# A change to a kernel

A Trainium2 kernel in raw Bass. Each change is traced through the code before it is run; then its result is given, and at the end why.

## The inputs

From the reference program:

~~~python
D_MODEL = 1024
BATCH = 1
SEQ = 512
DEPTH = 1
DEC_BATCH = 8
DEC_SEQ = 1
PAST_LEN = 4096
PAGE_SIZE = 128
HEAD_SIZE = 64
C_RWKV = D_MODEL // 2
N_RWKV_HEADS = C_RWKV // HEAD_SIZE
D_DECAY_LORA = 64
D_ICLR_LORA = 64
D_GATE_LORA = 128
GN_EPS = 64e-5
C_CONV = D_MODEL // 2
CONV_WIDTH = 31
N_MEM = 256
N_XHEADS = 4
XHEAD_DIM = D_MODEL // N_XHEADS
D_FF = -(-8 * D_MODEL // (3 * 256)) * 256
W_RWKV = 3 * C_RWKV + D_DECAY_LORA + D_ICLR_LORA + D_GATE_LORA
W_IN = W_RWKV + 2 * C_CONV + 2 * D_MODEL
NORM_EPS = 1e-6
LN_EPS = 1e-5
kernel_name = "rwkv7_conformer_gated_hybrid_step"
~~~

The reference program's inputs, by name, type and shape:

~~~text
x_prompt: float32 [1, 512, 1024]
x_sample: float32 [8, 1, 1024]
mem_prompt: float32 [1, 256, 1024]
state_rwkv: float32 [1, 8, 8, 64, 64]
state_shift: float32 [1, 8, 1792]
state_conv: float32 [1, 8, 30, 512]
cache_mem_k: float32 [1, 8, 256, 4, 256]
cache_mem_v: float32 [1, 8, 256, 4, 256]
w_in: float32 [1, 1024, 4864]
tshift_mu: float32 [1, 1792]
decay_w0: float32 [1, 512]
decay_w2: float32 [1, 64, 512]
iclr_a0: float32 [1, 512]
iclr_a2: float32 [1, 64, 512]
gate_g2: float32 [1, 128, 512]
k_k: float32 [1, 512]
k_a: float32 [1, 512]
r_k: float32 [1, 8, 64]
lnx_g: float32 [1, 512]
lnx_b: float32 [1, 512]
w_out_rwkv: float32 [1, 512, 1024]
glu_b: float32 [1, 1024]
conv_w: float32 [1, 31, 512]
conv_b: float32 [1, 512]
conv_ln_g: float32 [1, 512]
conv_ln_b: float32 [1, 512]
w_pw: float32 [1, 512, 1024]
b_pw: float32 [1, 1024]
merge_gate_b: float32 [1, 2048]
w_out: float32 [1, 1024, 1024]
g_mix_pre: float32 [1, 1024]
g_mix_post: float32 [1, 1024]
g_mem: float32 [1, 1024]
w_q: float32 [1, 1024, 1024]
w_k: float32 [1, 1024, 1024]
w_v: float32 [1, 1024, 1024]
w_o_x: float32 [1, 1024, 1024]
g_x_pre: float32 [1, 1024]
g_x_post: float32 [1, 1024]
g_ffn_pre: float32 [1, 1024]
g_ffn_post: float32 [1, 1024]
w_gate_up: float32 [1, 1024, 5632]
w_down: float32 [1, 2816, 1024]
~~~

## The kernel

This version passes the check below. Parts that the changes do not touch are left out, as marked.

~~~python
import concourse.bass as bass
from concourse import mybir
F32 = mybir.dt.float32
F32R = mybir.dt.float32r
ALU = mybir.AluOpType
ACT = mybir.ActivationFunctionType
AX = mybir.AxisListType
P = 128
D = 1024
KT = D // P
T = 512
B = 8
NT = T + B
HALF = NT // 2
C = 512
NP = C // P
# ... lines 17 to 20 left out
TAPS = 31
MEM = 256
CACHE_SLOTS = 11
XH, XHD = 4, D // 4
# ... lines 25 to 30 left out
VECTORS = [("decay_w0", 4), ("iclr_a0", 4), ("k_k", 4), ("k_a", 4), ("r_k", 4), ("lnx_g", 4), ("lnx_b", 4),
# ... lines 32 to 35 left out
B_GB = 30
B_K = 38
B_V = 46
B_MIX = 54
B_OUT = 70
# ... lines 41 to 61 left out
RAW_SLOTS = 4
# ... lines 63 to 65 left out
STEPS = [(name, q, e) for name, e in STEP_ENGINES for q in range(2)]
# ... lines 67 to 81 left out
def hybrid_step_kernel(nc, A, O):
    (y_prompt, y_sample, o_rwkv_p, o_shift_p, o_conv_p, o_memk, o_memv, o_rwkv_s, o_shift_s, o_conv_s) = O
# ... lines 84 to 86 left out
    cursor = [(nc.sbuf_base + 63) // 64 * 64]
    def buf(name, shape, dt=F32):
        size = 4
        for n in shape[1:]:
            size *= n
        t = nc.alloc_sbuf_tensor_at(name, shape, dt, offset=cursor[0])
        cursor[0] += (size + 31) // 32 * 32
        assert cursor[0] <= nc.sbuf_usable_end, (name, cursor[0])
        return t
# ... lines 96 to 103 left out
    eps = buf("eps", [P, 4])
    eps_copy = buf("eps_copy", [P, 4])
    prm = buf("prm", [P, 3, P])
    rs = buf("rs", [P, NT])
    w_raw = buf("w_raw", [P, RAW_SLOTS, KT, P])
    w_hi = buf("w_hi", [P, 2, KT, P], F32R)
    w_lo = buf("w_lo", [P, 2, KT, P], F32R)
    h_hi = buf("h_hi", [P, KT, NT], F32R)
    h_lo = buf("h_lo", [P, KT, NT], F32R)
    shared = cursor[0]
    gate_a = buf("gate_a", [P, KT, NT])
    y_fm = buf("y_fm", [P, NP, NT])
    bonus = buf("bonus", [P, NP, NT])
    g_fm = buf("g_fm", [P, NP, NT])
    conv_y = buf("conv_y", [P, NP, NT])
# ... lines 119 to 124 left out
    pair_base = cursor[0]
# ... lines 126 to 155 left out
    cursor[0] = shared
# ... lines 157 to 166 left out
    assert cursor[0] <= pair_base
    cursor[0] = pair_base
    gate_b = buf("gate_b", [P, KT, NT])
    kt = buf("kt", [P, KT, MEM])
    v_tok = buf("v_tok", [P, 2, D])
    attn_base = cursor[0]
# ... lines 173 to 178 stand in the diff
    vs_v = buf("vs_v", [P, HS // 2])
    vs_sa = buf("vs_sa", [P, HS // 2])
    vs_y = buf("vs_y", [P, HS // 2])
    vs_dot = buf("vs_dot", [P, 2])
    y_rows = buf("y_rows", [B, C])
    ln_tmp = buf("ln_tmp", [P, NT])
    ln_mu = buf("ln_mu", [P, NT])
    k_base = cursor[0]
# ... lines 187 to 192 stand in the diff
    vt = buf("vt", [B, 6, C])
    win_rows = buf("win_rows", [120, 2, C])
    cursor[0] = shared
    x_res = buf("x_res", [P, KT, NT])
    y_buf = buf("y_buf", [P, KT, NT])
    sq_acc = buf("sq_acc", [P, NT])
    sq_tmp = buf("sq_tmp", [P, 2, NT])
    stream_end = cursor[0]
    sc = buf("sc", [P, 2, B * XH])
    prob_s = buf("prob_s", [B * XH // 2, MEM])
# ... lines 203 to 211 left out
    cursor[0] = attn_base
    cache = buf("cache", [P, CACHE_SLOTS, D])
    q_bc = buf("q_bc", [P, 2, D])
    cursor[0] = attn_base
# ... lines 216 to 220 left out
    cursor[0] = pair_base
# ... lines 222 to 224 left out
    cursor[0] = pair_base + 4 * KT * NT
# ... lines 226 to 228 left out
    cursor[0] = attn_base
# ... lines 230 to 233 left out
    cursor[0] = stream_end
    f_hi = buf("f_hi", [P, FT, NT], F32R)
    assert cursor[0] <= attn_base
    cursor[0] = attn_base
# ... lines 238 to 240 left out
    cursor[0] = stream_end
    y_tok = buf("y_tok", [P, T // P, D])
    ys_tok = buf("ys_tok", [B, D])
    ps = nc.alloc_psum_tensor("ps", [P, 8, 512], F32)
    def sem(name):
        return nc.alloc_semaphore(name)
    w_landed = [sem(f"w_landed{i}") for i in range(RAW_SLOTS)]
    w_hi_ready, w_lo_ready, block_done = sem("w_hi_ready"), sem("w_lo_ready"), sem("block_done")
    out_taken = [sem("out_taken0"), sem("out_taken1")]
# ... lines 250 to 259 left out
    class Norm:
        squares, stats, rsqrt, scaled, hi, lo = (norm_squares, norm_stats, norm_rsqrt, norm_scaled, norm_hi, norm_lo)
        def __init__(self, turn):
            self.turn, self.tiles, self.split = turn - 1, KT * (turn - 1), KT * turn
    n_mix, n_mem = Norm(0), Norm(1)
    act_chain, dve_chain = sem("act_chain"), sem("dve_chain")
    counts = {"a": 0, "v": 0}
    def link_a(ins, n=1):
        ins.then_inc(act_chain, 1)
        counts["a"] += 1
        nc.scalar.wait_ge(act_chain, counts["a"])
    def link_v(ins):
        ins.then_inc(dve_chain, 1)
        counts["v"] += 1
        nc.vector.wait_ge(dve_chain, counts["v"])
# ... lines 275 to 280 left out
    def prm_col(name, i):
        at = 0
        for n, rows in VECTORS:
            if n == name:
                return prm[:, 1, at + i:at + i + 1]
            at += rows
    def mu_col(tile):
        return prm[:, 2, tile:tile + 1]
    def two(ap):
        return ap.rearrange("p (a b) -> p a b", a=2)
# ... lines 291 to 296 stand in the diff
            elif b < B_O:
                n, slots = b % 2, ((wx_hi, wx_lo),)
            else:
                n, slots = (b - B_O) % 6, ((wx_hi, wx_lo), (w_hi, w_lo), (wz_hi, wz_lo))
            hi, lo = slots[n // 2]
# ... lines 302 to 307 stand in the diff
            return finished(b - 4)
        if B_O <= b < B_O + 2:
            return finished(b - 2)
        if B_O + 2 <= b < B_O + 4:
            return finished(b - 6)
        if B_SKEW[0] <= b < B_PLAIN:
            return b - 5
        return b - 1
    def probs(h):
        rows = y_buf[:, 2 * h:2 * h + 2].rearrange("p k n -> p (k n)")[:, 0:T // P * MEM]
        return rows.rearrange("p (t m) -> p t m", m=MEM)
    def piece(pe, b, h, x_hi, x_lo, ks, x_ready=None, taken=None):
        hi, lo = weights(b)
        t = int(b >= B_O)
        for k in ks:
            if k == 0:
                pe.wait_ge(w_lo_ready, b + 1)
                if taken is not None:
                    pe.wait_ge(*taken)
# ... lines 327 to 331 left out
        if ks[-1] == KT - 1:
            mm.then_inc(block_done if h else a_done, 1)
    def dense(pe, b, s, x_hi, x_lo, kts=KT, k0=0, x0=0, width=HALF, parts=2, first=True, last=True,
              taken=None, x_ready=None, more=0):
        hi, lo = weights(b)
        pe.wait_ge(w_lo_ready, b + 1 + more)
        if taken is not None:
            pe.wait_ge(out_taken[s], taken)
        for k in range(k0, k0 + kts):
            if x_ready is not None:
                pe.wait_ge(x_ready[0], x_ready[1] + k + 1)
            for n, (w, x) in enumerate(((hi, x_hi), (hi, x_lo), (lo, x_hi))):
                for a in range(parts):
                    mm = nc.tensor.matmul(ps[:, 2 * s + a, 0:width], w[:, k, :],
                                          x[:, x0 + k, a * width:(a + 1) * width],
                                          start=(first and k == 0 and n == 0),
                                          stop=(last and k == block_kts(b) - 1 and n == 2))
        if k0 + kts == block_kts(b):
            mm.then_inc(block_done, 1)
    def wide_rows(slot):
# ... lines 352 to 365 stand in the diff
        if B_MIX <= b < B_OUT:
            return KT // 2
        return DOWN_KT[(b - B_DOWN) % 3] if b >= B_DOWN else KT
    def split_hi(b, more=0, more4=0):
        nc.scalar.wait_ge(w_landed[b % RAW_SLOTS], 16 * (b // RAW_SLOTS + 1) + 16 * more4)
        if freed(b) is not None:
            nc.scalar.wait_ge(block_done, freed(b) + more)
        kts = block_kts(b)
        nc.scalar.activation(weights(b)[0][:, 0:kts], w_raw[:, b % RAW_SLOTS, 0:kts], ACT.Copy).then_inc(w_hi_ready, 1)
    def pe_stats(norm, src, mean, tiles, width=HALF, parts=2):
# ... lines 376 to 382 left out
    def log_exp_table():
        nc.scalar.preload_act_table_set("natural_log_exp_and_others")
    def act_rsqrt(norm, out, src, eps_col):
        log_exp_table()
        nc.scalar.wait_ge(norm.stats, norm.turn + 1)
        link_a(nc.scalar.activation(out, src, ACT.Ln, bias=eps_col))
        nc.scalar.activation(out, out, ACT.Exp, scale=-0.5).then_inc(norm.rsqrt, 1)
    def act_split(norm, src, hi, tiles=KT):
        for k in range(tiles):
            nc.scalar.wait_ge(norm.scaled, norm.tiles + k + 1)
            nc.scalar.activation(hi[:, k], src[:, k], ACT.Copy).then_inc(norm.hi, 1)
    def dve_scale_split(norm, x, scale, gain, tmp, lo, hi, tiles=KT):
        nc.vector.wait_ge(norm.rsqrt, norm.turn + 1)
        for k in range(tiles + 1):
# ... lines 397 to 399 left out
            if k:
                nc.vector.wait_ge(norm.hi, norm.split + k)
                nc.vector.tensor_tensor(lo[:, k - 1], tmp[:, k - 1], hi[:, k - 1].bitcast(F32), ALU.subtract
                                        ).then_inc(norm.lo, 1)
# ... lines 404 to 429 left out
    attn_exp, attn_max, conv_hi, conv_lo = sem("attn_exp"), sem("attn_max"), sem("conv_hi"), sem("conv_lo")
    conv_ready, conv_scaled, conv_silu, f_hi_ready = sem("conv_ready"), sem("conv_scaled"), sem("conv_silu"), sem("f_hi_ready")
    f_lo_ready, gn_centred, gn_mean_mm = sem("f_lo_ready"), sem("gn_centred"), sem("gn_mean_mm")
    gn_rsqrt, gn_scaled, gn_squares, gn_var_mm = sem("gn_rsqrt"), sem("gn_scaled"), sem("gn_squares"), sem("gn_var_mm")
    k_tok_ready, k_used, ln_centred, ln_mean = sem("k_tok_ready"), sem("k_used"), sem("ln_centred"), sem("ln_mean")
    ln_rsqrt, ln_squares, ln_var, mem_back = sem("ln_rsqrt"), sem("ln_squares"), sem("ln_var"), sem("mem_back")
    mem_landed, mem_stored, mem_taken, mem_turned = sem("mem_landed"), sem("mem_stored"), sem("mem_taken"), sem("mem_turned")
    merged, mixed_hi, mixed_lo, o_hi = sem("merged"), sem("mixed_hi"), sem("mixed_lo"), sem("o_hi")
# ... lines 438 to 440 left out
    rwkv_hi, rwkv_lo, rwkv_made = sem("rwkv_hi"), sem("rwkv_lo"), sem("rwkv_made")
    sc_turned, score_mm, shift_taken = sem("sc_turned"), sem("score_mm"), sem("shift_taken")
    ss_landed, ss_stored, state_stored, state_taken = sem("ss_landed"), sem("ss_stored"), sem("state_stored"), sem("state_taken")
# ... lines 444 to 446 left out
    win_taken, ss_made = sem("win_taken"), sem("ss_made")
    x2_landed, x2_taken_a, x2_taken_v, x2_turned = sem("x2_landed"), sem("x2_taken_a"), sem("x2_taken_v"), sem("x2_turned")
    y_landed, y_ready, y_turn_a, y_turn_v = sem("y_landed"), sem("y_ready"), sem("y_turn_a"), sem("y_turn_v")
    y_turned, y_turns, ys_made, ys_stored = sem("y_turned"), sem("y_turns"), sem("ys_made"), sem("ys_stored")
# ... lines 451 to 455 left out
    with nc.Block() as block:
        @block.sync
        def _(sp):
            def load(b, src, more=0, kts=KT):
                if not (isinstance(b, int) and b < RAW_SLOTS):
                    sp.wait_ge(w_lo_ready, b - RAW_SLOTS + 1 + more)
                sp.dma_start(w_raw[:, b % RAW_SLOTS, 0:kts], src).then_inc(w_landed[b % RAW_SLOTS], 16)
# ... lines 463 to 484 left out
            sp.dma_start(o_conv_s[0][:, 0:TAPS - 2, :], A["state_conv"][0][:, 1:TAPS - 1, :]).then_inc(state_stored, 16)
# ... lines 486 to 491 left out
            for a in range(2):
                for u in range(4):
                    b = B_V + 4 * a + u
                    sp.wait_ge(w_lo_ready, b - RAW_SLOTS + 1)
                    sp.dma_start(wide_rows(w_raw[:, b % RAW_SLOTS]),
                                 weight_view("w_v")[:, 2 * u:2 * u + 2, 512 * a:512 * (a + 1)]
                                 ).then_inc(w_landed[b % RAW_SLOTS], 16)
            with sp.Fori(0, KT // 2) as i:
                for u in range(4):
                    name = ("w_pw", "w_out_rwkv")[u % 2]
                    load(B_MIX + u, weight_view(name)[:, :, bass.ds(i * (2 * P) + P * (u // 2), P)],
                         more=4 * i, kts=KT // 2)
            for m in range(KT):
                load(B_OUT + m, weight_view("w_out")[:, :, P * m:P * m + P])
            def load_cache(t):
# ... lines 507 to 510 left out
                if t == 5:
                    sp.wait_ge(block_done, finished(B_Q + 1))
# ... lines 513 to 550 left out
            sp.dma_start(o_conv_s[0][:, TAPS - 2, :], glu_out[:, :]).then_inc(state_stored, 16)
# ... lines 552 to 560 left out
            with sp.Fori(0, KT // 4) as i:
                for u in range(12):
                    kts, k0 = DOWN_KT[u % 3], sum(DOWN_KT[:u % 3])
                    load(B_DOWN + u, weight_view("w_down")[:, k0:k0 + kts, bass.ds(i * (4 * P) + P * (u // 3), P)],
                         more=12 * i, kts=kts)
# ... lines 566 to 573 left out
            sp.wait_ge(ss_stored, 16)
        @block.gpsimd
        def _(pool):
# ... lines 577 to 583 left out
            for j, v in enumerate((NORM_EPS, GN_EPS, LN_EPS, LN_HALF)):
                pool.memset(eps[:, j:j + 1], v).then_inc(consts_made, 1)
# ... lines 586 to 605 left out
            def split_lo(b, more=0):
                pool.wait_ge(w_hi_ready, b + 1 + more)
                kts = block_kts(b)
                hi, lo = weights(b)
                pool.tensor_tensor(lo[:, 0:kts], w_raw[:, b % RAW_SLOTS, 0:kts], hi[:, 0:kts].bitcast(F32),
                                   ALU.subtract).then_inc(w_lo_ready, 1)
            pool.wait_ge(consts_made, N_CONSTS)
            split_lo(0)
            split_lo(1)
            def split_lows(b0, end):
                with pool.Fori(0, (end - b0) // RAW_SLOTS) as i:
                    for u in range(RAW_SLOTS):
                        split_lo(b0 + u, more=RAW_SLOTS * i)
                for b in range(end - (end - b0) % RAW_SLOTS, end):
                    split_lo(b)
            def add_branch(post):
# ... lines 622 to 628 stand in the diff
            for b in range(B_O + 6, B_UP + 8):
                split_lo(b)
            split_lows(B_UP + 8, B_DOWN - 2)
            for b in range(B_DOWN - 2, N_BLOCKS):
                split_lo(b)
            add_branch(p_ffn)
        @block.tensor
        def _(pe):
# ... lines 637 to 686 left out
            pe.wait_ge(n_mix.lo, n_mix.split + 2)
            dense(pe, 0, 0, h_hi, h_lo, x_ready=(n_mix.lo, n_mix.split))
            pe.wait_ge(prm_landed, 16 * (len(VECTORS) + 2))
# ... lines 690 to 704 left out
            def step(p, k):
                name, q, _ = STEPS[k]
# ... lines 707 to 906 left out
            pe.wait_ge(conv_ready, 1)
# ... lines 908 to 915 left out
            def conv_var(c):
                pe.wait_ge(ln_squares, c + 1)
                if c == 0:
                    pe.wait_ge(n_mem.rsqrt, n_mem.turn + 1)
                for a in range(2):
                    mm = small(ps[:, 6 + a, 0:HALF], conv_mean[:, :], ln_buf(c)[:, a * HALF:(a + 1) * HALF],
                               start=(c == 0), stop=(c == NP - 1))
                mm.then_inc(ln_var, 1)
            def head_stat(j, src, matrix, done):
                for a in range(2):
                    mm = small(ps[:, 4 + 2 * (j % 2) + a, 0:HALF], matrix, src[:, a * HALF:(a + 1) * HALF])
                mm.then_inc(done, 1)
# ... lines 928 to 933 stand in the diff
                head_stat(j, y_fm[:, j], head_mean[:, :], gn_mean_mm)
            def gn_var(j):
                pe.wait_ge(gn_squares, j + 1)
                head_stat(j, ln_buf(j), head_mean[:, :], gn_var_mm)
            def key_block(m):
                b = B_K + m
                dense(pe, b, b % 2, m_hi, m_lo, width=MEM, parts=1, taken=b // 2, x_ready=(n_mem.lo, n_mem.split) if m == 0 else None)
            key_block(0)
# ... lines 942 to 973 stand in the diff
                    at = KT * m + k
                    mm = tr(ps[:, 4 + at // 4, P * (at % 4):P * (at % 4) + P], kt[:, k, P * m:P * m + P], ident[:, :])
            mm.then_inc(mem_back, 1)
            pe.wait_ge(conv_lo, NP)
            pe.wait_ge(rwkv_lo, NP)
            with pe.Fori(0, KT // 2) as i:
                for u in range(4):
                    b = B_MIX + u
                    dense(pe, b, b % 2, h_hi, h_lo, kts=KT // 2, x0=NP * (u % 2), taken=b // 2 + 2 * i, more=4 * i)
# ... lines 983 to 1001 left out
            def rest_b(t, b0, free):
                for m in range(2, KT):
                    b = b0 + m
                    taken = (out_taken[b % 2], b // 2)
# ... lines 1006 to 1142 left out
            def o_piece(m, h, ks=every, x_ready=None):
                b = B_O + m
                taken = (out_taken[b % 2], b // 2) if h else (a_taken, 11 + m) if m >= 2 else None
# ... lines 1146 to 1205 left out
        def _(act):
# ... lines 1207 to 1212 left out
            def row_roots(cols):
                link_a(go(x_stat[:, cols], x_stat[:, cols], ACT.Ln, scale=1.0 / D, bias=eps[:, 0:1]))
                go(x_stat[:, cols], x_stat[:, cols], ACT.Exp, scale=-0.5).then_inc(x_rsqrt, 1)
# ... lines 1216 to 1225 left out
            go(x_tok[:, 2], x_tok[:, 2], ACT.Copy, scale=x_stat[:, 3:4]).then_inc(x_scaled_a, 1)
            go(x_tok[:, 3, D // 2:D], x_tok[:, 3, D // 2:D], ACT.Copy, scale=x_stat[:, 4:5]).then_inc(x_scaled_a, 1)
# ... lines 1228 to 1230 left out
            for k in range(KT):
                act.wait_ge(x_turned, 3 + k)
                go(h_hi[:, k, 0:T], ps[:, k, :], ACT.Copy, scale=mix_gain[:, k:k + 1]).then_inc(n_mix.hi, 1)
# ... lines 1234 to 1240 left out
            def tile_out(b, j, tile):
                act.wait_ge(block_done, b + 1)
                go(two(p_ext[:, j, 1:1 + NT]), out_view(b % 2), ACT.Copy).then_inc(out_taken[b % 2], 1)
# ... lines 1244 to 1255 left out
            def gate_out(b, dst, col):
                act.wait_ge(block_done, b + 1)
                go(two(dst), out_view(b % 2), ACT.Sigmoid, bias=col).then_inc(out_taken[b % 2], 1)
# ... lines 1259 to 1283 left out
            def decays(p):
# ... lines 1285 to 1287 left out
                go(two(sig[:, :]), ps[:, 6:8, 0:HALF], ACT.Sigmoid, bias=prm_col("decay_w0", p)).then_inc(lora_taken, 1)
                act.wait_ge(lora_mm, 5 * p + 2)
                go(two(iclr[:, :]), ps[:, 6:8, 0:HALF], ACT.Sigmoid, bias=prm_col("iclr_a0", p)).then_inc(lora_taken, 1)
            def key_squares_and_gate(p):
                act.wait_ge(xs_ready, p + 1)
                go(tmp1[:, :], xs[:, 1], ACT.Square, scale=prm_col("k_k", p)).then_inc(kk_squares, 1)
                act.wait_ge(lora_mm, 5 * p + 3)
                go(two(g_fm[:, p]), ps[:, 6:8, 0:HALF], ACT.Copy).then_inc(lora_taken, 1)
# ... lines 1296 to 1301 left out
            def exponentials(p):
                act.wait_ge(kk_max, p + 1)
                link_a(go(kkn[:, :], kkn[:, :], ACT.Ln, scale=LN_SCALE))
                go(kkn[:, :], kkn[:, :], ACT.Exp, scale=-0.5, bias=eps[:, 3:4]).then_inc(kk_rsqrt, 1)
# ... lines 1306 to 1309 left out
                go(cum[:, :], cum[:, :], ACT.Exp, scale=-DECAY).then_inc(decays_ready, 1)
# ... lines 1311 to 1371 left out
            for g in range(2):
                act.dma_start(vs[g:P:2, 0:5, :], vec_scratch[0:5].rearrange("v b (h j) -> (b h) v j", j=HS)
                              ).then_inc(ss_landed, 16)
            act.dma_start(vs_v[:, :], vec_scratch[5].rearrange("b (h i) -> (b h) i", i=HS // 2)).then_inc(ss_landed, 16)
            act.wait_ge(mem_turned, 1)
            go(mem_fm[:, :, :], ps[:, 4:8, :].rearrange("p b (k n) -> p (b k) n", k=2), ACT.Copy).then_inc(mem_taken, 1)
            act.wait_ge(mem_taken, 1)
            act.wait_ge(state_kept, NP)
            for k in range(KT):
# ... lines 1381 to 1394 stand in the diff
                act.wait_ge(ln_centred, c + 1)
                if c >= 2:
                    act.wait_ge(ln_var, c - 1)
                go(ln_buf(c), conv_y[:, c], ACT.Square).then_inc(ln_squares, 1)
            def key_out(m):
# ... lines 1400 to 1428 stand in the diff
            def gn_root(j):
                if j == 0:
                    log_exp_table()
# ... lines 1432 to 1483 stand in the diff
            act.wait_ge(merged, KT)
            go(h_hi[:, :, 0:B], gate_b[:, :, T:NT], ACT.Copy).then_inc(mixed_hi, 1)
            for m in range(KT):
                go(h_hi[:, m, B:NT], gate_b[:, m, 0:T], ACT.Copy).then_inc(mixed_hi, 1)
            act.wait_ge(mixed_lo, KT)
            def post_square(post, o, done, m):
                act.wait_ge(block_done, done)
                if m >= 2:
                    act.wait_ge(post.added, post.tiles + m - 1)
                go(two(sq_tmp[:, m % 2]), out_view(o % 2), ACT.Square).then_inc(post.squares, 1)
            def half_view(b, h):
                return ps[:, 2 * (b % 2) + h, 0:TOK_N[int(b >= B_O)][h]]
            def branch_piece(t, b, m, h):
                n = piece_no(t, m, h)
                act.wait_ge(*((a_done, 13 + m if t else m - 1) if h == 0 else (block_done, b + 1)))
                if n >= 2:
                    act.wait_ge(post_added, n - 1)
                if h is None:
                    go(two(sq_tmp[:, n % 2]), out_view(b % 2), ACT.Square).then_inc(post_squares, 1)
                    go(two(y_buf[:, m]), out_view(b % 2), ACT.Copy).then_inc(out_taken[b % 2], 1)
# ... lines 1504 to 1506 left out
            def half_root(q):
# ... lines 1508 to 1510 left out
                go(mean, mean, ACT.Exp, scale=-0.5).then_inc(post_rsqrt, 1)
            def next_root(q):
# ... lines 1513 to 1515 left out
                go(mean, mean, ACT.Exp, scale=-0.5).then_inc(norm_rsqrt, 1)
# ... lines 1517 to 1520 left out
            def next_highs(q, ks):
                for k in ks:
                    act.wait_ge(norm_scaled, KT * (q + 1) + k + 1)
                    go(h_hi[:, k, TOK[q // 2][q % 2]], ps[:, 4 + k % 2, 0:TOK_N[q // 2][q % 2]], ACT.Copy).then_inc(norm_hi, 1)
            def query_out(m, h):
                b = B_Q + m
                act.wait_ge(*((a_done, 6 + m + 1) if h == 0 else (block_done, finished(b))))
                if h is None:
                    go(two(y_buf[:, m]), out_view(b % 2), ACT.Copy).then_inc(out_taken[b % 2], 1)
# ... lines 1530 to 1535 stand in the diff
            branch_piece(0, B_OUT, 0, None)
            split_hi(B_OUT + 5)
            split_hi(B_OUT + 6)
            branch_piece(0, B_OUT + 1, 1, None)
            split_hi(B_OUT + 7)
            branch_piece(0, B_OUT + 2, 2, 0)
            branch_piece(0, B_OUT + 3, 3, 0)
# ... lines 1543 to 1590 left out
            def exps(h):
                act.wait_ge(attn_max, h + 1)
                for t in range(T // P):
                    j = 4 * h + t
                    go(probs(h)[:, t], ps[:, 4 + 2 * (h % 2) + t // 2, MEM * (t % 2):MEM * (t % 2 + 1)], ACT.Exp,
                       scale=XHD ** -0.5, bias=stat[:, 0, j:j + 1], accum_out=stat[:, 1, j:j + 1]).then_inc(attn_exp, 1)
# ... lines 1597 to 1601 left out
            def o_high(h):
                act.wait_ge(weighed, h + 1)
                go(h_hi[:, 2 * h:2 * h + 2, B:NT], ps[:, 4:6, :] if h == 2 else ps[:, 2:4, :], ACT.Copy).then_inc(o_hi, 1)
# ... lines 1605 to 1675 left out
            def gate_piece(j, h):
                b = B_UP + 2 * j
                if h == 0:
# ... lines 1679 to 1681 left out
                    go(silu[:, TOK[1][0]], half_view(b, 0), ACT.Silu).then_inc(a_taken, 1)
                else:
                    if j:
                        act.wait_ge(out_taken[1], B_UP // 2 + j)
                    act.wait_ge(block_done, b + 1)
                    if h:
                        go(silu[:, TOK[1][1]], half_view(b, 1), ACT.Silu).then_inc(out_taken[0], 1)
                    else:
                        go(two(silu[:, :]), out_view(0), ACT.Silu).then_inc(out_taken[0], 1)
# ... lines 1691 to 1739 left out
        def _(dve):
            V = nc.vector
            stt, tt, ts = V.scalar_tensor_tensor, V.tensor_tensor, V.tensor_scalar
# ... lines 1743 to 1802 left out
            def step_out(p, k):
# ... lines 1804 to 1807 left out
                if name == "chain":
                    tt(s_all[:, q + 1, :], ps[:, 4, 0:HS], h_add[:, q, :], ALU.add).then_inc(step_v, 1)
# ... lines 1810 to 1841 left out
            def sum_decays(p):
                dve.wait_ge(lora_taken, 3 * p + 1)
                link_v(V.tensor_tensor_scan(cum[:, :], scan_mask[:, :], sig[:, 0:T], 0.0, ALU.mult, ALU.add))
                tt(sig[:, 0:T], cum[:, :], sig[:, 0:T], ALU.subtract).then_inc(cum_ready, 1)
            def key_rows(p):
# ... lines 1847 to 1850 left out
                stt(tmp2[:, :], xs[:, 0], prm_col("r_k", p), kh[:, :], ALU.mult, ALU.mult).then_inc(rk_ready, 1)
            def key_norm(p):
                dve.wait_ge(lora_mm, 5 * p + 4)
                ts(two(kkn[:, :]), ps[:, 6:8, 0:HALF], 1e-24, None, ALU.max).then_inc(kk_max, 1)
# ... lines 1855 to 1858 left out
            def bonus_rows(p):
                dve.wait_ge(lora_mm, 5 * p + 5)
                tt(two(bonus[:, p]), ps[:, 6:8, 0:HALF], two(xs[:, 2]), ALU.mult).then_inc(bonus_taken, 1)
# ... lines 1862 to 1876 left out
            def glu_rows(p):
                b0 = first_block(p)
                dve.wait_ge(block_done, b0 + 2)
                dve.wait_ge(out_taken[b0 % 2], b0 // 2 + 1)
                stt(two(glu[:, TAPS - 1:TAPS - 1 + NT]), out_view((b0 + 1) % 2), prm_col("glu_b", p), two(glu_sig[:, :]),
                    ALU.add, ALU.mult).then_inc(out_taken[(b0 + 1) % 2], 1)
# ... lines 1883 to 1885 left out
                V.tensor_copy(eps_copy[:, :], eps[:, :]).then_inc(val_taken, 1)
# ... lines 1887 to 1951 left out
            ins.then_inc(conv_ready, 1)
            def over_i(ap):
                return ap.unsqueeze(1).to_broadcast([P, HS // 2, HS])
            def over_j(ap):
                return ap.unsqueeze(2).to_broadcast([P, HS // 2, HS])
            dve.wait_ge(ss_landed, 64)
            tt(vs[:, 5, :], vs[:, 4, :], vs[:, 0, :], ALU.mult)
            link_v(tt(ss_tmp[:, :, :], ss[:, :, :], over_i(vs[:, 2, :]), ALU.mult))
            link_v(V.tensor_reduce(vs_sa[:, :], ss_tmp[:, :, :], AX.X, ALU.add))
            link_v(tt(ss_tmp[:, :, :], ss[:, :, :], over_i(vs[:, 5, :]), ALU.mult))
            link_v(V.tensor_reduce(vs_y[:, :], ss_tmp[:, :, :], AX.X, ALU.add))
            link_v(tt(ss_tmp[:, 0, :], vs[:, 3, :], vs[:, 0, :], ALU.mult))
            link_v(tt(ss_tmp[:, 1, :], vs[:, 1, :], vs[:, 0, :], ALU.mult))
            link_v(V.tensor_reduce(vs_dot[:, :], ss_tmp[:, 0:2, :], AX.X, ALU.add))
            link_v(stt(vs_y[:, :], vs_sa[:, :], vs_dot[:, 0:1], vs_y[:, :], ALU.mult, ALU.add))
            stt(vs_y[:, :], vs_v[:, :], vs_dot[:, 1:2], vs_y[:, :], ALU.mult, ALU.add).then_inc(ys_made, 1)
            dve_scale_split(n_mem, mem_fm, rs[:, 0:MEM], "g_mem", v_fm, m_lo, m_hi)
# ... lines 1969 to 1984 stand in the diff
                    dve.wait_ge(y_ready, 1)
                tt(two(y_fm[:, j]), two(y_fm[:, j]), ps[:, 4 + 2 * (j % 2):6 + 2 * (j % 2), 0:HALF], ALU.subtract
                   ).then_inc(gn_centred, 1)
            def gn_scale(j):
                dve.wait_ge(gn_rsqrt, j + 1)
                dve.wait_ge(gn_centred, j + 1)
                stt(y_fm[:, j], y_fm[:, j], prm_col("lnx_g", j), ln_buf(j), ALU.mult, ALU.mult).then_inc(gn_scaled, 1)
# ... lines 1992 to 2027 stand in the diff
            for m in range(KT):
                dve.wait_ge(mixed_hi, m + 2)
                tt(h_lo[:, m, B:NT], gate_b[:, m, 0:T], h_hi[:, m, B:NT].bitcast(F32), ALU.subtract).then_inc(mixed_lo, 1)
            def post_take(post, o, m):
                dve.wait_ge(post.squares, post.tiles + m + 1)
                V.tensor_copy(two(y_buf[:, m]), out_view(o % 2)).then_inc(out_taken[o % 2], 1)
                if m:
                    dve.wait_ge(post.added, post.tiles + m)
                    ins = tt(sq_acc[:, :], sq_acc[:, :], sq_tmp[:, m % 2], ALU.add)
# ... lines 2037 to 2039 left out
            def post_add(post, gain):
                dve.wait_ge(post.rsqrt, post.turn + 1)
                dve.wait_ge(out_taken[0], post.taken)
                dve.wait_ge(out_taken[1], post.taken)
                for k in range(KT):
                    scaled = stt(y_buf[:, k], y_buf[:, k], prm_col(gain, k), rs[:, :], ALU.mult, ALU.mult)
                    if k % 2:
                        link_v(scaled)
                        tt(x_res[:, k], x_res[:, k], y_buf[:, k], ALU.add).then_inc(post.x_ready, 1)
# ... lines 2049 to 2074 left out
            def next_split(q, ks, gain):
# ... lines 2076 to 2079 left out
                for k0 in ks[::2]:
# ... lines 2081 to 2085 left out
                    for k in (k0, k0 + 1):
                        dve.wait_ge(norm_hi, KT * (q + 2) + k + 1)
                        tt(h_lo[:, k, cols], ps[:, 4 + k % 2, 0:width], h_hi[:, k, cols].bitcast(F32),
                           ALU.subtract).then_inc(norm_lo, 1)
# ... lines 2090 to 2135 left out
            def o_low(h):
                dve.wait_ge(o_hi, h + 1)
                tt(h_lo[:, 2 * h:2 * h + 2, B:NT], ps[:, 4:6, :] if h == 2 else ps[:, 2:4, :], h_hi[:, 2 * h:2 * h + 2, B:NT].bitcast(F32), ALU.subtract
                   ).then_inc(o_lo, 1)
            def sample_scores(b):
                dve.wait_ge(q_landed[b % 2], 16 * (b // 2 + 1))
                for m in range(2):
                    t = 2 * b + m
                    dve.wait_ge(cache_landed[t % CACHE_SLOTS], 16 * (t // CACHE_SLOTS + 1))
                    for h in range(XH):
                        keys = cache[:, t % CACHE_SLOTS, XHD * h:XHD * (h + 1)]
                        ins = V.tensor_tensor_reduce(keys, keys, q_bc[:, b % 2, XHD * h:XHD * (h + 1)], 1.0, 0.0,
# ... lines 2148 to 2158 stand in the diff
                ts(stat_s[:, g, 0:1], stat_s[:, g, 0:1], XHD ** -0.5, None, ALU.mult).then_inc(attn_max, 1)
            def sample_norm(g):
                dve.wait_ge(attn_exp, 4 * XH + g + 1)
                link_v(V.reciprocal(stat_s[:, g, 1:2], stat_s[:, g, 1:2]))
                ts(prob_s[:, :], prob_s[:, :], stat_s[:, g, 1:2], None, ALU.mult).then_inc(prob_s_ready, 1)
# ... lines 2164 to 2213 left out
            def up_piece(j, h):
# ... lines 2215 to 2218 left out
                else:
                    dve.wait_ge(block_done, b + 1)
# ... lines 2221 to 2223 left out
            def f_low(j):
                dve.wait_ge(out_taken[1], B_UP // 2 + j + 1)
                dve.wait_ge(f_hi_ready, j + 1)
                tt(f_lo[:, j], y_buf[:, j], f_hi[:, j].bitcast(F32), ALU.subtract).then_inc(f_lo_ready, 1)
# ... lines 2228 to 2237 left out
            def up_block(j, more=0):
                b = B_UP + 2 * j + 1
                dve.wait_ge(block_done, b + 1 + 2 * more)
                dve.wait_ge(out_taken[0], B_UP // 2 + j + 1 + more)
                dve.wait_ge(f_lo_ready, j + more)
                tt(two(f_tmp[:, j % 2]), out_view(1), two(silu[:, :]), ALU.mult).then_inc(out_taken[1], 1)
                dve.wait_ge(out_taken[1], B_UP // 2 + j + 1 + more)
                dve.wait_ge(f_hi_ready, j + 1 + more)
                at = bass.ds(j + more, 1) if not isinstance(more, int) else slice(j, j + 1)
                tt(f_lo[:, at].rearrange("p o n -> p (o n)"), f_tmp[:, j % 2],
                   f_hi[:, at].rearrange("p o n -> p (o n)").bitcast(F32), ALU.subtract).then_inc(f_lo_ready, 1)
# ... lines 2249 to 2277 left out
~~~

## The check

Each version is built for the chip and then run in the instruction-level simulator with its race detector on. The run must end, and the outputs must be finite and agree with the reference within bounds. A version can fail by a data race, a semaphore race, a deadlock, NaN or inf, wrong values, a read of memory that it has not written, or a refusal by the build. The simulator fills memory that was never written with NaN and refuses most reads of bytes that still belong to an earlier tile.

## Change 1, to the kernel above

~~~diff
--- before.py
+++ after.py
@@ -173,6 +173,7 @@
     m_hi = buf("m_hi", [P, KT, MEM], F32R)
     m_lo = buf("m_lo", [P, KT, MEM], F32R)
     win = buf("win", [P, NP, B, TAPS])
+    cursor[0] += 4 * (KT * P - NP * B * TAPS)
     ss = buf("ss", [P, HS // 2, HS])
     ss_tmp = buf("ss_tmp", [P, HS // 2, HS])
     vs = buf("vs", [P, 6, HS])
@@ -187,6 +188,13 @@
     v_fm = buf("v_fm", [P, KT, MEM])
     cursor[0] = k_base
     k_tok = buf("k_tok", [P, 2, D])
+    cursor[0] = k_base
+    sx_hi = buf("sx_hi", [P, KT, P], F32R)
+    sx_lo = buf("sx_lo", [P, KT, P], F32R)
+    cursor[0] = pair_base + 4 * KT * NT + 4 * KT // 2 * MEM
+    kx_hi = buf("kx_hi", [P, KT, P], F32R)
+    cursor[0] = attn_base + 2 * 4 * KT * MEM
+    kx_lo = buf("kx_lo", [P, KT, P], F32R)
     cursor[0] = pair_base + 4 * KT * NT
     mem_tok = buf("mem_tok", [P, 2, D])
     mem_fm = buf("mem_fm", [P, KT, MEM])
@@ -291,6 +299,11 @@
     def out_view(s):
         return ps[:, 2 * s:2 * s + 2, 0:HALF]
     def weights(b):
+        if b == B_K:
+            return kx_hi[:, :], kx_lo[:, :]
+        if B_K < b < B_MIX:
+            n = (b - B_K - 1) % 3
+            return (sx_hi[:, :], sx_lo[:, :]) if n == 2 else (w_hi[:, n], w_lo[:, n])
         if B_SKEW[0] <= b < B_PLAIN:
             if b < B_O - 2:
                 n, slots = (b - B_SKEW[0]) % 6, ((wy_hi, wy_lo), (wx_hi, wx_lo), (w_hi, w_lo))
@@ -302,6 +315,10 @@
             return hi[:, n % 2], lo[:, n % 2]
         return w_hi[:, b % 2], w_lo[:, b % 2]
     def freed(b):
+        if b in (B_K, B_K + 3):
+            return None
+        if B_K < b < B_MIX + 2:
+            return b - 2
         if b < 2 or B_SKEW[0] <= b < B_SKEW[0] + 4 or B_O + 4 <= b < B_O + 6:
             return None
         if B_O - 2 <= b < B_O:
@@ -352,14 +369,15 @@
         return slot.rearrange("p k c -> p (k c)").rearrange("p (k c) -> p k c", k=2)
     def dense_values(pe, a, u):
         b = B_V + 4 * a + u
+        hi, lo = weights(b)
         pe.wait_ge(w_lo_ready, b + 1)
         if u == 0:
             pe.wait_ge(out_taken[a], B_V // 2)
         for kk in range(2):
             k = 2 * u + kk
-            for n, (w, x) in enumerate(((w_hi, m_hi), (w_lo, m_hi), (w_hi, m_lo))):
+            for n, (w, x) in enumerate(((hi, m_hi), (lo, m_hi), (hi, m_lo))):
                 for m in range(2):
-                    mm = nc.tensor.matmul(ps[:, 2 * a + m, :], x[:, k, P * m:P * (m + 1)], wide_rows(w[:, b % 2])[:, kk, :],
+                    mm = nc.tensor.matmul(ps[:, 2 * a + m, :], x[:, k, P * m:P * (m + 1)], wide_rows(w)[:, kk, :],
                                           start=(k == 0 and n == 0), stop=(k == KT - 1 and n == 2))
         mm.then_inc(block_done, 1)
     def block_kts(b):
@@ -622,7 +640,10 @@
                 for k in range(0, KT, 2):
                     pool.wait_ge(branch_scaled, post.odds + k // 2 + 1)
                     pool.tensor_tensor(x_res[:, k], x_res[:, k], y_buf[:, k], ALU.add).then_inc(x_even_ready, 1)
-            split_lows(2, B_MIX)
+            split_lows(2, B_K)
+            pool.wait_ge(conv_ready, 1)
+            for b in range(B_K, B_K + 3):
+                split_lo(b)
             split_lows(B_MIX, B_OUT)
             for b in range(B_OUT, B_O + 3):
                 split_lo(b)
@@ -928,6 +949,7 @@
             def gn_mean(j):
                 if j == 0:
                     pe.wait_ge(y_ready, 1)
+                if j == 1:
                     pe.wait_ge(ln_rsqrt, 1)
                 if j >= 2:
                     pe.wait_ge(gn_rsqrt, j - 1)
@@ -942,32 +964,33 @@
             key_block(1)
             conv_var(0)
             conv_var(1)
-            key_block(2)
-            conv_var(2)
-            conv_var(3)
-            key_block(3)
             pe.wait_ge(ln_centred, NP)
             pe.wait_ge(y_landed, 16)
             for p in range(NP):
                 mm = tr(ps[:, 4, B * p:B * p + B], y_rows[:, P * p:P * p + P], ident[0:B, 0:B])
             mm.then_inc(y_turned, 1)
+            key_block(2)
+            conv_var(2)
+            conv_var(3)
+            key_block(3)
+            gn_mean(0)
             key_block(4)
-            gn_mean(0)
             gn_mean(1)
             key_block(5)
             gn_var(0)
             gn_var(1)
             key_block(6)
             gn_mean(2)
+            key_block(7)
             gn_mean(3)
-            key_block(7)
+            dense_values(pe, 0, 0)
             gn_var(2)
+            dense_values(pe, 0, 1)
             gn_var(3)
-            for a in range(2):
-                for u in range(4):
-                    dense_values(pe, a, u)
-            pe.wait_ge(out_taken[1], B_MIX // 2)
-            pe.wait_ge(out_taken[0], B_MIX // 2)
+            dense_values(pe, 0, 2)
+            dense_values(pe, 0, 3)
+            for u in range(4):
+                dense_values(pe, 1, u)
             pe.wait_ge(gn_rsqrt, NP)
             for m in range(2):
                 for k in range(KT):
@@ -1381,14 +1404,16 @@
                 go(v_fm[:, k], mem_fm[:, k], ACT.Square).then_inc(n_mem.squares, 1)
             gate_b_out(5)
             split_hi(B_GB + 7)
+            act.wait_ge(conv_ready, 1)
+            split_hi(B_K)
             act_rsqrt(n_mem, rs[:, 0:MEM], ps[:, 6, 0:MEM], eps[:, 0:1])
             gate_b_out(6)
-            split_hi(B_GB + 8)
+            split_hi(B_K + 1)
             act.wait_ge(ys_made, 1)
             act.dma_start(y_scratch.rearrange("b (h i) -> (b h) i", i=HS // 2), vs_y[:, :]).then_inc(ys_stored, 16)
             act_split(n_mem, v_fm, m_hi)
             gate_b_out(7)
-            split_hi(B_GB + 9)
+            split_hi(B_K + 2)
             act.wait_ge(ys_stored, 16)
             act.dma_start(y_rows[:, :], y_scratch).then_inc(y_landed, 16)
             def conv_square(c):
@@ -1400,29 +1425,6 @@
                 b = B_K + m
                 act.wait_ge(block_done, b + 1)
                 go(kt[:, m], ps[:, 2 * (b % 2), 0:MEM], ACT.Copy).then_inc(out_taken[b % 2], 1)
-            key_out(0)
-            split_hi(B_K + 2)
-            conv_square(0)
-            conv_square(1)
-            key_out(1)
-            split_hi(B_K + 3)
-            conv_square(2)
-            conv_square(3)
-            key_out(2)
-            split_hi(B_K + 4)
-            log_exp_table()
-            act.wait_ge(ln_var, NP)
-            act.wait_ge(n_mem.lo, n_mem.split + KT)
-            link_a(go(two(rs[:, :]), ps[:, 6:8, 0:HALF], ACT.Ln, bias=eps[:, 2:3]))
-            go(rs[:, :], rs[:, :], ACT.Exp, scale=-0.5).then_inc(ln_rsqrt, 1)
-            key_out(3)
-            split_hi(B_K + 5)
-            for c in range(NP):
-                act.wait_ge(conv_scaled, c + 1)
-                go(conv_y[:, c], conv_y[:, c], ACT.Silu, bias=prm_col("conv_ln_b", c)).then_inc(conv_silu, 1)
-            act.wait_ge(conv_silu, NP)
-            for c in range(NP):
-                go(h_hi[:, c], conv_y[:, c], ACT.Copy).then_inc(conv_hi, 1)
             def gn_square(j):
                 act.wait_ge(gn_centred, j + 1)
                 go(ln_buf(j), y_fm[:, j], ACT.Square).then_inc(gn_squares, 1)
@@ -1432,52 +1434,89 @@
                 act.wait_ge(gn_var_mm, j + 1)
                 link_a(go(two(ln_buf(j)), ps[:, 4 + 2 * (j % 2):6 + 2 * (j % 2), 0:HALF], ACT.Ln, bias=eps[:, 1:2]))
                 go(ln_buf(j), ln_buf(j), ACT.Exp, scale=-0.5).then_inc(gn_rsqrt, 1)
-            key_out(4)
+            def value_out(a):
+                act.wait_ge(block_done, B_V + 4 * a + 4)
+                go(v_tok[:, :, 512 * a:512 * (a + 1)], ps[:, 2 * a:2 * a + 2, :], ACT.Copy).then_inc(out_taken[a], 4)
+            log_exp_table()
+            conv_square(0)
+            conv_square(1)
+            key_out(0)
+            act.wait_ge(n_mem.lo, n_mem.split + KT)
+            split_hi(B_K + 3)
+            key_out(1)
+            split_hi(B_K + 4)
+            conv_square(2)
+            conv_square(3)
+            key_out(2)
+            split_hi(B_K + 5)
+            act.wait_ge(ln_var, NP)
+            link_a(go(two(rs[:, :]), ps[:, 6:8, 0:HALF], ACT.Ln, bias=eps[:, 2:3]))
+            go(rs[:, :], rs[:, :], ACT.Exp, scale=-0.5).then_inc(ln_rsqrt, 1)
+            key_out(3)
             split_hi(B_K + 6)
             gn_square(0)
+            key_out(4)
+            split_hi(B_K + 7)
             gn_square(1)
             key_out(5)
-            split_hi(B_K + 7)
+            split_hi(B_V)
             gn_root(0)
             gn_root(1)
             key_out(6)
-            split_hi(B_K + 8)
+            split_hi(B_V + 1)
             act.wait_ge(gn_scaled, 1)
             gn_square(2)
+            key_out(7)
+            split_hi(B_V + 2)
             act.wait_ge(gn_scaled, 2)
             gn_square(3)
-            key_out(7)
+            split_hi(B_V + 3)
             gn_root(2)
+            split_hi(B_V + 4)
             gn_root(3)
-            for j in range(NP):
+            def conv_gate(c):
+                act.wait_ge(conv_scaled, c + 1)
+                go(conv_y[:, c], conv_y[:, c], ACT.Silu, bias=prm_col("conv_ln_b", c)).then_inc(conv_silu, 1)
+            def conv_high(c):
+                act.wait_ge(conv_silu, c + 1)
+                go(h_hi[:, c], conv_y[:, c], ACT.Copy).then_inc(conv_hi, 1)
+            def rwkv_high(j):
                 act.wait_ge(rwkv_made, j + 1)
                 go(h_hi[:, NP + j], y_fm[:, j], ACT.Copy).then_inc(rwkv_hi, 1)
-            for m in range(KT):
-                b = B_V + m
-                split_hi(b + 1)
-                if m % 4 == 3:
-                    act.wait_ge(block_done, b + 1)
-                    go(v_tok[:, :, 512 * (m // 4):512 * (m // 4 + 1)], ps[:, 2 * (m // 4):2 * (m // 4) + 2, :], ACT.Copy
-                       ).then_inc(out_taken[m // 4], 4)
-            act.wait_ge(ss_made, 1)
-            act.dma_start(o_rwkv_s[0].rearrange("b h (g i) j -> (b h g) i j", g=2), ss[:, :, :]).then_inc(ss_stored, 16)
-            act.wait_ge(n_mem.lo, n_mem.split + KT)
+            conv_gate(0)
+            conv_gate(1)
+            split_hi(B_V + 5)
+            value_out(0)
+            conv_gate(2)
+            conv_gate(3)
+            conv_high(0)
+            conv_high(1)
+            split_hi(B_V + 6)
+            conv_high(2)
+            conv_high(3)
+            rwkv_high(0)
+            split_hi(B_V + 7)
+            rwkv_high(1)
+            rwkv_high(2)
+            rwkv_high(3)
+            split_hi(B_MIX)
+            split_hi(B_MIX + 1)
+            value_out(1)
             act.wait_ge(mem_back, 1)
             go(k_tok[:, :, :].rearrange("p m d -> p (m d)"), ps[:, 4:8, :].rearrange("p b n -> p (b n)"), ACT.Copy
                ).then_inc(k_tok_ready, 1)
+            split_hi(B_MIX + 2)
             act.wait_ge(k_tok_ready, 1)
             act.dma_start(o_memk[0, 0].rearrange("(m p) h d -> p m (h d)", p=P), k_tok[:, :, :]).then_inc(mem_stored, 16)
-            split_hi(B_MIX + 1)
-            act.wait_ge(ss_stored, 16)
             act.dma_start(x_tok2[:, :, :], A["x_prompt"][0].rearrange("(t p) d -> p t d", p=P)).then_inc(x2_landed, 16)
             act.dma_start(xs_tok2[:, :], A["x_sample"][:, 0, :]).then_inc(x2_landed, 16)
-            for b in range(B_MIX + 2, B_MIX + 5):
+            for b in range(B_MIX + 3, B_OUT):
                 split_hi(b)
-            with act.Fori(0, KT // 2 - 2) as i:
-                for u in range(4):
-                    split_hi(B_MIX + 5 + u, more=4 * i, more4=i)
-            for b in range(B_OUT - 3, B_OUT + 2):
-                split_hi(b)
+                if b == B_MIX + 9:
+                    act.wait_ge(ss_made, 1)
+                    act.dma_start(o_rwkv_s[0].rearrange("b h (g i) j -> (b h g) i j", g=2), ss[:, :, :]).then_inc(ss_stored, 16)
+            split_hi(B_OUT)
+            split_hi(B_OUT + 1)
             act.wait_ge(out_taken[1], B_MIX // 2)
             act.dma_start(o_memv[0, 0].rearrange("(m p) h d -> p m (h d)", p=P), v_tok[:, :, :]).then_inc(mem_stored, 16)
             act.wait_ge(block_done, B_OUT)
@@ -1530,6 +1569,7 @@
                 else:
                     go(y_buf[:, m, TOK[0][h]], half_view(b, h), ACT.Copy).then_inc(out_taken[b % 2] if h else a_taken, 1)
             log_exp_table()
+            act.wait_ge(ss_stored, 16)
             split_hi(B_OUT + 2)
             split_hi(B_OUT + 3)
             split_hi(B_OUT + 4)
@@ -1969,16 +2009,22 @@
             dve.wait_ge(ln_mean, 1)
             for c in range(NP):
                 tt(two(conv_y[:, c]), two(conv_y[:, c]), ps[:, 4:6, 0:HALF], ALU.subtract).then_inc(ln_centred, 1)
-            dve.wait_ge(ln_rsqrt, 1)
-            dve.wait_ge(ln_centred, NP)
-            for c in range(NP):
+            def split_lo(b):
+                dve.wait_ge(w_hi_ready, b + 1)
+                dve.wait_ge(w_lo_ready, b)
+                hi, lo = weights(b)
+                tt(lo, w_raw[:, b % RAW_SLOTS], hi.bitcast(F32), ALU.subtract).then_inc(w_lo_ready, 1)
+            def conv_scale(c):
+                dve.wait_ge(ln_rsqrt, 1)
+                dve.wait_ge(ln_centred, NP)
                 stt(conv_y[:, c], conv_y[:, c], prm_col("conv_ln_g", c), rs[:, :], ALU.mult, ALU.mult
                     ).then_inc(conv_scaled, 1)
-            for c in range(NP):
+            def conv_low(c):
                 dve.wait_ge(conv_hi, c + 1)
                 tt(h_lo[:, c], conv_y[:, c], h_hi[:, c].bitcast(F32), ALU.subtract).then_inc(conv_lo, 1)
-            dve.wait_ge(y_turned, 1)
-            V.tensor_copy(y_fm[:, :, T:NT], ps[:, 4, 0:NP * B].rearrange("p (c b) -> p c b", b=B)).then_inc(y_ready, 1)
+            def rwkv_low(j):
+                dve.wait_ge(rwkv_hi, j + 1)
+                tt(h_lo[:, NP + j], y_fm[:, j], h_hi[:, NP + j].bitcast(F32), ALU.subtract).then_inc(rwkv_lo, 1)
             def gn_centre(j):
                 dve.wait_ge(gn_mean_mm, j + 1)
                 if j == 0:
@@ -1992,36 +2038,68 @@
                 dve.wait_ge(gn_scaled, j + 1)
                 link_v(stt(y_fm[:, j], y_fm[:, j], prm_col("lnx_b", j), bonus[:, j], ALU.add, ALU.add))
                 tt(y_fm[:, j], y_fm[:, j], g_fm[:, j], ALU.mult).then_inc(rwkv_made, 1)
+            def sample_state(n):
+                if n == 0:
+                    link_v(tt(ss[:, :, :], ss[:, :, :], over_i(vs[:, 4, :]), ALU.mult))
+                elif n == 1:
+                    link_v(tt(ss_tmp[:, :, :], over_j(vs_sa[:, :]), over_i(vs[:, 3, :]), ALU.mult))
+                elif n == 3:
+                    link_v(tt(ss_tmp[:, :, :], over_j(vs_v[:, :]), over_i(vs[:, 1, :]), ALU.mult))
+                elif n == 2:
+                    link_v(tt(ss[:, :, :], ss[:, :, :], ss_tmp[:, :, :], ALU.add))
+                else:
+                    tt(ss[:, :, :], ss[:, :, :], ss_tmp[:, :, :], ALU.add).then_inc(ss_made, 1)
+            split_lo(B_K + 3)
+            dve.wait_ge(y_turned, 1)
+            V.tensor_copy(y_fm[:, :, T:NT], ps[:, 4, 0:NP * B].rearrange("p (c b) -> p c b", b=B)).then_inc(y_ready, 1)
+            split_lo(B_K + 4)
+            split_lo(B_K + 5)
+            conv_scale(0)
+            conv_scale(1)
             gn_centre(0)
+            conv_scale(2)
+            conv_scale(3)
+            split_lo(B_K + 6)
             gn_centre(1)
+            split_lo(B_K + 7)
+            split_lo(B_V)
             gn_scale(0)
             gn_scale(1)
+            split_lo(B_V + 1)
             gn_centre(2)
+            split_lo(B_V + 2)
             gn_centre(3)
+            split_lo(B_V + 3)
             gn_scale(2)
+            split_lo(B_V + 4)
             gn_scale(3)
-            for j in range(NP):
-                dve.wait_ge(rwkv_hi, j + 1)
-                tt(h_lo[:, NP + j], y_fm[:, j], h_hi[:, NP + j].bitcast(F32), ALU.subtract).then_inc(rwkv_lo, 1)
-            link_v(tt(ss[:, :, :], ss[:, :, :], over_i(vs[:, 4, :]), ALU.mult))
-            link_v(tt(ss_tmp[:, :, :], over_j(vs_sa[:, :]), over_i(vs[:, 3, :]), ALU.mult))
-            link_v(tt(ss[:, :, :], ss[:, :, :], ss_tmp[:, :, :], ALU.add))
-            link_v(tt(ss_tmp[:, :, :], over_j(vs_v[:, :]), over_i(vs[:, 1, :]), ALU.mult))
-            tt(ss[:, :, :], ss[:, :, :], ss_tmp[:, :, :], ALU.add).then_inc(ss_made, 1)
-            b_pw0 = sum(n for _, n in VECTORS[:[n for n, _ in VECTORS].index("b_pw")])
-            with dve.Fori(0, KT // 2) as i:
-                for j in range(2):
-                    ga = gate_a[:, bass.ds(2 * i + j, 1)].rearrange("p o (a b) -> p (o a) b", a=2)
-                    gb = gate_b[:, bass.ds(2 * i + j, 1)].rearrange("p o (a b) -> p (o a) b", a=2)
-                    m_no, taken = B_MIX + 2 * j, B_MIX // 2 + j + 1
-                    dve.wait_ge(block_done, m_no + 1 + 4 * i)
-                    stt(gb, out_view(0), prm[:, 1, bass.ds(2 * i + (b_pw0 + j), 1)], gb, ALU.add, ALU.mult
-                        ).then_inc(out_taken[0], 1)
-                    dve.wait_ge(block_done, m_no + 2 + 4 * i)
-                    tt(ga, out_view(1), ga, ALU.mult).then_inc(out_taken[1], 1)
-                    dve.wait_ge(out_taken[0], taken + 2 * i)
-                    dve.wait_ge(out_taken[1], taken + 2 * i)
-                    tt(gb, ga, gb, ALU.add).then_inc(merged, 1)
+            split_lo(B_V + 5)
+            conv_low(0)
+            conv_low(1)
+            split_lo(B_V + 6)
+            conv_low(2)
+            conv_low(3)
+            rwkv_low(0)
+            split_lo(B_V + 7)
+            rwkv_low(1)
+            rwkv_low(2)
+            rwkv_low(3)
+            sample_state(0)
+            sample_state(1)
+            def gated(m):
+                taken = B_MIX // 2 + m + 1
+                ga, gb = two(gate_a[:, m]), two(gate_b[:, m])
+                dve.wait_ge(block_done, B_MIX + 2 * m + 1)
+                stt(gb, out_view(0), prm_col("b_pw", m), gb, ALU.add, ALU.mult).then_inc(out_taken[0], 1)
+                dve.wait_ge(block_done, B_MIX + 2 * m + 2)
+                tt(ga, out_view(1), ga, ALU.mult).then_inc(out_taken[1], 1)
+                dve.wait_ge(out_taken[0], taken)
+                dve.wait_ge(out_taken[1], taken)
+                tt(gb, ga, gb, ALU.add).then_inc(merged, 1)
+            for m in range(KT):
+                gated(m)
+                if m < 3:
+                    sample_state(2 + m)
             dve.wait_ge(merged, KT)
             dve.wait_ge(mixed_hi, 1)
             tt(h_lo[:, :, 0:B], gate_b[:, :, T:NT], h_hi[:, :, 0:B].bitcast(F32), ALU.subtract)
@@ -2148,11 +2226,6 @@
                                                      ALU.mult, ALU.add, sc[:, m, XH * b + h:XH * b + h + 1])
                     ins.then_inc(k_used, 1)
             half = B * XH // 2
-            def split_lo(b):
-                dve.wait_ge(w_hi_ready, b + 1)
-                dve.wait_ge(w_lo_ready, b)
-                hi, lo = weights(b)
-                tt(lo[:, :], w_raw[:, b % RAW_SLOTS], hi[:, :].bitcast(F32), ALU.subtract).then_inc(w_lo_ready, 1)
             def sample_max(g):
                 dve.wait_ge(sc_turned, g + 1)
                 link_v(V.tensor_reduce(stat_s[:, g, 0:1], ps[0:half, 6, 0:MEM], AX.X, ALU.max, negate=True))
~~~

### Trace

**Step 1, the hunks in order.**
- 173: 128 bytes are added after `win`, so `ss`, `ss_tmp` and `vs` move.
- 187: `sx_hi/sx_lo` go at `k_base`, `kx_hi` in the second half of `kt`, `kx_lo` over `win`.
- 291, 302: `weights` and `freed` change for blocks 38 to 55.
- 352: `dense_values` takes its slot from `weights(b)`.
- 622: Pool makes lows 2..37, waits `conv_ready`, makes 38..40, then 54 and up.
- 928, 942: PE order of the key, norm and value blocks; two `out_taken` waits leave.
- 1381, 1400, 1432: ACT order; `ss_stored` wait leaves the x_tok2 DMA.
- 1530: `ss_stored` wait arrives before `split_hi(B_OUT+2)`.
- 1969, 1992: DVE makes lows 41..53, interleaved; the mix loop is unrolled with `sample_state`.
- 2148: the old DVE `split_lo` leaves; the earlier definition serves.

**Step 2, addresses.** `gate_b` takes 8·520·4 = 16640 bytes. `kt` starts there and takes 8192. `4 * KT // 2 * MEM` = 16·256 = 4096, so `kx_hi` is `kt[:, 4:8]`, also the second half of `mem_tok`. `kx_lo` is at attn_base+16384, the start of `win` (4·8·31·4 = 3968 bytes). The padding is 4·(1024−992) = 128, so `ss` starts exactly after the 4096 bytes of `kx_lo`. `sx_hi` and `sx_lo` fill the 8192 bytes of `v_fm`. `vt` and `win_rows` (12288+4096) end at attn_base+16384, where `kx_lo` begins. The growth is 128 bytes; the total cannot be formed.

**Step 3, can a weight slot be overwritten early?** Slots: 38 kx, 39 w0, 40 w1, 41 sx, 42 w0, ... 51 w0, 52 w1, 53 sx, 54 w0, 55 w1. `freed(39)`=37 covers block 36, the last on w0; `freed(40)`=38 covers 37. A middle one, 47 (sx), waits 45, so block 44 is finished. 54 waits 52 (block 51 finished), 55 waits 53 (block 52). 56 waits 55, so 54 is finished. Each value is correct.

**Step 4, the overlays.** `kx_hi` against `mem_tok`: ACT has passed `act.wait_ge(mem_turned, 1)`. `kx_lo` against `win`: Pool waits `conv_ready`, the printed end of the convolution; its reads are left out. `key_out(4)` writes over `kx_hi` after block_done 43, so block 38 is finished. `sx_hi` against `v_fm`: `act.wait_ge(n_mem.lo, n_mem.split + KT)` precedes `split_hi(B_K + 3)`, and DVE's own `split_lo` waits for that high. `k_tok` over `sx` comes after `value_out(1)`, block_done 54. `v_tok` over `mem_fm` follows the same n_mem.lo wait.

**Step 5, PSUM banks.** The y transposes in bank 4 follow `ln_centred` NP. `gn_mean(0)` in banks 4-5 waits `y_ready`. `gn_mean(1)` in 6-7 waits `ln_rsqrt`, raised behind the Ln that read them. `gn_mean(2)` and `(3)` wait `gn_rsqrt` 1 and 2. The kt transposes into 4-7 wait `gn_rsqrt` 4. Do they see all of `kt` without the removed waits? Block 46 waited out_taken[0] ≥ 23, which includes `key_out(6)`; block 50 waited out_taken[1] ≥ 23, which includes `key_out(7)`. Block 54 waits 27 = 23+4 from `value_out(0)`. No conflict is left.

**Step 6, deadlock by hand.** ACT `key_out(2)` needs block 40: Pool's low 40 and `key_out(0)`, both earlier. `key_out(3)` needs low 41 from DVE, whose high precedes `key_out(1)`. DVE low 43 needs high 43, issued before the LN root. `gn_square(0)` needs `gn_centre(0)`, behind `conv_scale(1)`, behind `ln_rsqrt`, already raised. `gn_square(3)` needs DVE low 48, whose high was issued just before. `split_hi(50)` needs block 47 and thus low 47, made before `gn_centre(2)`. `split_hi(53)` needs block 50; low 50 precedes `gn_scale(3)`. `ss_made` at block 63 needs `gated(2)`, blocks 58 and 59. The chain moves throughout.

**Step 7, the values.** `sample_state` runs 0, 1, then 2 (add), 3 (second product), 4 (add), the old order, with `link_v` between. `gated(m)` uses B_MIX+2m and +1 and `prm_col("b_pw", m)`, as the loop did. `wide_rows(w)` gets the same [P, KT, P] form. The F32R highs are bitcast for the DVE subtract. The operands are legal.

**Step 8, who raises `w_lo_ready`, and in what order?** Up to 40 it is Pool. DVE takes over with `dve.wait_ge(w_lo_ready, b)`: at 41 that is all of Pool's increments. The takeover is ordered. The way back is Pool's `split_lo(54)`, whose only wait is `pool.wait_ge(w_hi_ready, 55)`; it has no wait on `w_lo_ready`. Does high 54 imply that DVE's low 53 is finished? `split_hi(54)` waits block_done 52, so block 51 ran and w_lo_ready reached 52. Its load waits `54 - 4 + 1` = 51. Between highs 53 and 54 ACT runs `rwkv_high(1..3)`, which wait `rwkv_made`. DVE raises the last of those in `gn_scale(3)`, before `split_lo(51)`. Nothing there covers lows 52 and 53.

**Step 9, the consequence.** With w_lo_ready at 53, DVE may still stand in `rwkv_low(0)` or in `split_lo(53)` while ACT finishes high 54 and Pool finishes low 54. Pool's increment makes 54. PE's `pe.wait_ge(w_lo_ready, b + 1)` for block 53 is 54 and is met by the wrong increment, so it may read `sx_lo` half written. SP's load of 57 waits 54 too and overwrites raw slot 1, which DVE reads. In time DVE probably gets there first, since three activations and a split lie between, but no semaphore orders it.

**Step 10, the remaining places.** The x_tok2 DMA no longer waits `ss_stored`. Its address is in left-out lines; 16384+4096 bytes from attn_base would end exactly at `ss`, but this stays open. `split_hi(B_OUT+2)` has the wait in front. ACT's early `conv_ready` wait depends on DVE lines left out.

**Step 11, weighing.** Addresses, slots, banks, progress and arithmetic close. The hand-back of `w_lo_ready` from DVE to Pool at block 54 does not: waits for 53 and 54 can be met by increments of either engine. The run would probably compute right values, so the forecast is that the detector reports the semaphore first, with the resulting data race behind it. A pass remains possible if the detector judges only the order that occurred.

Verdict before the run: it fails with a semaphore race (chance of passing: 36 in 100).

### Result

The version failed with a semaphore race.

~~~text
SemaphoreRace: Pool (I-782) increments semaphore 105:w_lo_ready from 54 to 55 and is not ordered after SP (I-12102)'s wait for it >= 53, which can be met by DVE (I-11294) (incremented it to 53) and also by this update: on hardware the wait may pass after either.
~~~

## Trying a fix

Step 8 found it: Pool's low 54 raises `w_lo_ready` from 54 to 55 without waiting for DVE. SP's load of block 56 waits 53, DVE's low 52 supplies it, and neither orders Pool. Waiting for `B_MIX` before Pool resumes restores the order.

~~~diff
--- before.py
+++ after.py
@@ -645,4 +645,5 @@
             for b in range(B_K, B_K + 3):
                 split_lo(b)
+            pool.wait_ge(w_lo_ready, B_MIX)
             split_lows(B_MIX, B_OUT)
             for b in range(B_OUT, B_O + 3):
~~~

At 54 every low through block 53 is counted, so Pool's later increments follow all of DVE's, and the waits of SP and PE for 53 and 54 are covered. DVE reaches `split_lo(53)` without needing low 54, so no cycle arises; no memory is added. What remains is a second fault behind the first, perhaps in overlays whose readers stand in left-out lines. A pass is likely. Chance of passing: 86 in 100.

The patched version passed the check.

The pass confirms the cure in the simulator; the patched version was not run on a chip. Pool now waits until lows 41 to 53 are counted before it makes low 54, giving up that low's overlap with DVE's lows 52 and 53. "Pool's later increments follow all of DVE's" holds for those blocks: Pool skips `B_O + 3` to `B_O + 5`, likely DVE's. Pool's resumption at `B_O + 6` prints no such wait; its order likely rests on left-out lines.

## Why change 1 failed

An increment that a wait did not count is safe when ordered after that wait, or after the increments it did count. Before the change Pool alone made lows 2 to 53, so its own queue order supplied this. With DVE in between, a wait or a chain of waits must supply it; the patch's wait on the counter does so directly. A chip could be harmed if DVE lags, since the engines are unsynchronized (the Trainium skill's architecture page).

The trace in hindsight. The forecast was right. Step 8 decided it: Pool's `split_lo(54)` has no wait on `w_lo_ready`, and high 54 covers lows only up to 51. Step 9 worked out the neighbouring case, wait 54 with block 53 and the load of 57; the message names wait 53, which step 11 includes in "waits for 53 and 54". The "probably gets there first" of step 9 is a guess about timing, and the data race of step 11 was not reported. Step 4 on the convolution's last reads and step 10 on the x_tok2 address and `conv_ready` rested on left-out lines. The patched version keeps all of these and passed, so the simulator found no fault there; it settles nothing about the chip.

To carry over. When a change moves part of a counting semaphore's increments to another engine, check both the takeover and the hand-back: the first increment of the engine that takes over or resumes must be ordered after the increments that each earlier wait counts, or after that wait itself. A wait on the counter for the other engine's last count is the direct way.
